# A change to a kernel

A Trainium2 kernel in Tile. Each change is traced through the code before it is run; then its result is given, and at the end why.

## The inputs

From the reference program:

~~~python
D_MODEL = 2048
BATCH = 1
SEQ = 256
DEPTH = 2
CHUNK = 64
N_META = 16
Q_BLOCK = 128
N_MIXERS = 2
RMS_EPS = 1e-6
DA_HEADS = 8
DA_HEAD_DIM = D_MODEL // (2 * DA_HEADS)
DA_V_DIM = 2 * DA_HEAD_DIM
ROPE_THETA = 500000.0
ROPE_DIM = DA_HEAD_DIM // 4
POOL_WINDOWS = (2, 4, 8, 16)
POOL_GROUPS = len(POOL_WINDOWS)
POOL_GROUP_DIM = D_MODEL // POOL_GROUPS
N_ATTN_LAYERS = (DEPTH + 1) // 2
N_POOL_LAYERS = DEPTH // 2
kernel_name = "hybrid_diffattn_pool_streaming_trunk"
_drawn_inputs = setup_inputs
def setup_inputs(seed: int = 0) -> dict:
    key = jax.random.key(seed)
    ks = jax.random.split(key, 16)
    D = D_MODEL
    f = jnp.float32
    nrm = jax.random.normal
    return {
        "x": nrm(ks[0], (BATCH, SEQ, D), f),
        "meta_tokens": nrm(ks[1], (N_META, D), f),
        "pre_norm_g": 1.0 + 0.05 * nrm(ks[2], (DEPTH, D), f),
        "post_norm_g": 1.0 + 0.05 * nrm(ks[3], (DEPTH, D), f),
        "attn_w_in": nrm(ks[4], (N_ATTN_LAYERS, D, 4 * D), f) * D ** -0.5,
        "attn_w_out": nrm(ks[5], (N_ATTN_LAYERS, D, D), f) * D ** -0.5,
        "attn_lambda_q1": 0.1 * nrm(ks[6], (N_ATTN_LAYERS, DA_HEAD_DIM), f),
        "attn_lambda_k1": 0.1 * nrm(ks[7], (N_ATTN_LAYERS, DA_HEAD_DIM), f),
        "attn_lambda_q2": 0.1 * nrm(ks[8], (N_ATTN_LAYERS, DA_HEAD_DIM), f),
        "attn_lambda_k2": 0.1 * nrm(ks[9], (N_ATTN_LAYERS, DA_HEAD_DIM), f),
        "attn_subln_g": 1.0 + 0.05 * nrm(ks[10], (N_ATTN_LAYERS, DA_V_DIM), f),
        "pool_w_in": nrm(ks[11], (N_POOL_LAYERS, D, 2 * D), f) * D ** -0.5,
        "pool_w_group": nrm(ks[12], (N_POOL_LAYERS, POOL_GROUPS, POOL_GROUP_DIM, POOL_GROUP_DIM), f) * POOL_GROUP_DIM ** -0.5,
        "pool_scale": 1.0 + 0.1 * nrm(ks[13], (N_POOL_LAYERS, D), f),
        "pool_w_out": nrm(ks[14], (N_POOL_LAYERS, D, D), f) * D ** -0.5,
    }
def setup_inputs(seed=0):
    import zlib
    import numpy as np
    out = dict(_drawn_inputs(seed))
    spreads = {}
    factors = {}
    for name, (base, spread) in spreads.items():
        noise = np.random.default_rng([zlib.crc32(name.encode()), seed]).standard_normal(out[name].shape)
        drawn = base * np.exp(spread * noise) if base else spread * noise
        out[name] = __import__('jax').numpy.asarray(drawn.astype(out[name].dtype))
    for name, factor in factors.items():
        out[name] = (out[name] * factor).astype(out[name].dtype)
    return out
~~~

## The kernel

This version passes the check below.

~~~python
import math
from contextlib import ExitStack
import numpy as np
import concourse.bass as bass
import concourse.tile as tile
from concourse import mybir
from concourse._compat import with_exitstack
F32 = mybir.dt.float32
F32R = mybir.dt.float32r
AF = mybir.ActivationFunctionType
ALU = mybir.AluOpType
AX = mybir.AxisListType
P = 128
D = 2048
KT = D // P
SEQ = 256
NMETA = 16
L = SEQ + NMETA
CHUNK = 64
NH = 8
DH = 128
ROPE = 32
THETA = 500000.0
EPS = 1e-6
WINDOWS = (2, 4, 8, 16)
LAM_INIT = 0.8 - 0.6 * math.exp(-0.3 * 0)
SCALE = DH ** -0.5
MASKED = -3.0e38
FIRST = (0, 1, 16, 17)
CW = 2048
TOK = ((0, 16), (16, 144), (144, 272))
WIN = (0, 16, 144)
C_PRE0, C_PRE1, C_POST0, C_SCALE, C_SUB, C_LAM, C_END = 0, 16, 32, 48, 64, 66, 70
@with_exitstack
def trunk(ctx: ExitStack, tc: tile.TileContext, first, hT, xt, gpost1, rope, w_in, w_out, p_in, p_grp, p_out, out):
    nc = tc.nc
    dve, act, pool, pe = nc.vector, nc.scalar, nc.gpsimd, nc.tensor
    const = ctx.enter_context(tc.tile_pool(name="const", bufs=1))
    wpool = ctx.enter_context(tc.tile_pool(name="wpool", bufs=3))
    base = ctx.enter_context(tc.tile_pool(name="base", bufs=1))
    psum = ctx.enter_context(tc.tile_pool(name="psum", bufs=8, space=bass.MemoryType.PSUM))
    def bank(name):
        return psum.tile([P, 512], F32, tag="bank", name=name)
    chunks = []
    for h in range(NH):
        for t in (2 * h, 2 * h + 1, 16 + 2 * h, 17 + 2 * h, 32 + 2 * h, 33 + 2 * h):
            chunks.append(w_in[t])
    chunks += [w_in[48 + t] for t in range(KT)]
    chunks += [w_out[t] for t in range(KT)]
    order1 = []
    for t in range(KT):
        order1.append(("u", t))
        if t in (8, 11, 14):
            order1.append(("m", (8, 11, 14).index(t)))
    order1 += [("g", 0), ("g", 1), ("m", 3)] + [("g", t) for t in range(2, KT)]
    for kind, t in order1:
        chunks.append(p_in[t] if kind == "u" else p_in[16 + t] if kind == "g" else p_grp[t])
    chunks += [p_out[t] for t in range(KT)]
    NCH = len(chunks)
    raw, halves, rest = {}, {}, {}
    def load(i, parts=1):
        if i >= NCH or i in raw:
            return
        t = wpool.tile([P, CW], F32, tag="raw", name=f"raw{i}", bufs=2)
        w = CW // parts
        for q in range(parts):
            nc.sync.dma_start(t[:, q * w:(q + 1) * w], chunks[i][:, q * w:(q + 1) * w])
        raw[i] = t
    def split(i, parts=1, dst=None):
        if i >= NCH or i in halves:
            return
        load(i, parts)
        if dst is None:
            hi = wpool.tile([P, CW], F32R, tag="hi", name=f"hi{i}")
            lw = wpool.tile([P, CW], F32R, tag="lo", name=f"lo{i}")
        else:
            hi, lw = dst
        w = CW // parts
        for q in range(parts):
            s = slice(q * w, (q + 1) * w)
            act.copy(hi[:, s], raw[i][:, s])
            rest[i] = dve.tensor_tensor(out=lw[:, s], in0=raw[i][:, s], in1=hi.bitcast(F32)[:, s], op=ALU.subtract)
        halves[i] = (hi, lw)
    cur = [0]
    def fold(f, o):
        n = f.shape[1] // 2
        while n:
            dve.tensor_tensor(out=o.unsqueeze(1) if n == 1 else f[:, 0:n, :], in0=f[:, 0:n, :], in1=f[:, n:2 * n, :], op=ALU.add)
            n //= 2
    def take(ahead=True):
        i = cur[0]
        cur[0] += 1
        split(i)
        if ahead:
            split(i + 1)
            load(i + 2)
        return halves[i]
    def mm3(o, wh, wl, xh, xl, first, last):
        pe.matmul(o, wh, xh, start=first, stop=False)
        pe.matmul(o, wh, xl, start=False, stop=False)
        pe.matmul(o, wl, xh, start=False, stop=last)
    def mm2(ps, wh, wl, x, first, last):
        n = x.shape[-1]
        pe.matmul(ps[:, 0:2 * n], wh, x, start=first, stop=False, skip_group_check=not first)
        pe.matmul(ps[:, 0:n], wl, x[:, 0], start=False, stop=last)
    def busy(n):
        ps = bank("busy")
        for _ in range(n):
            pe.matmul(ps[:, 0:P], ones, ones, start=True, stop=True)
    sp = const.tile([P, C_END], F32, name="sp")
    rp = const.tile([P, 2, L], F32, name="rp")
    ones = const.tile([P, P], F32, name="ones")
    dve.memset(ones, 1.0)
    ident = const.tile([P, P], F32, name="ident")
    pool.memset(ident, 0.0)
    pool.affine_select(out=ident, in_=ident, pattern=[[-1, P]], compare_op=ALU.not_equal, fill=1.0,
                       base=0, channel_multiplier=1)
    warm = const.tile([P, 1], F32, name="warm")
    ones_r = const.tile([P, P], F32R, name="ones_r")
    pool.tensor_copy(ones_r, ones)
    mhalf = const.tile([P, 3], F32, name="mhalf")
    pool.memset(mhalf, -0.5)
    rcol0 = const.tile([P, 3], F32, name="rcol0")
    lamc = const.tile([P, 1], F32, name="lamc")
    class Norm:
        def __init__(self, sq, name, r=None, wait=False):
            self.pb = bank(f"rms_{name}")
            self.name, self.v = name, None
            self.mean(sq)
            if not wait:
                self.power(r)
        def mean(self, sq):
            c = 505 if self.v is None else 508
            for j in range(3):
                self.last = pe.matmul(self.pb[:, c + j:c + j + 1], sq[:, WIN[j]:WIN[j] + P], ones[:, 0:1], start=True, stop=True)
            v = const.tile([P, 3], F32, tag="nv", name=f"v_{self.name}_{c}", bufs=2)
            if self.v is None:
                dve.tensor_scalar(out=v, in0=self.pb[:, c:c + 3], scalar1=1.0 / D, scalar2=EPS, op0=ALU.mult, op1=ALU.add)
            else:
                dve.scalar_tensor_tensor(out=v, in0=self.pb[:, c:c + 3], scalar=1.0 / D, in1=self.v, op0=ALU.mult, op1=ALU.add)
            self.v = v
        def power(self, r=None):
            self.r = r if r is not None else const.tile([P, 3], F32, tag="nr", name=f"r_{self.name}")
            pool.tensor_tensor(out=self.r, in0=self.v, in1=mhalf, op=ALU.pow)
        def spread(self):
            for j, (a, b) in enumerate(TOK):
                self.last = pe.matmul(self.pb[:, a:b], self.r[:, j:j + 1].broadcast_to([P, P]), ident[:, 0:b - a], start=True, stop=True)
            return self.pb[:, 0:L]
    r0 = const.tile([P, L], F32, name="r0")
    xs = base.tile([P, 2, KT, L], F32R, tag="xs", name="xs")
    xh, xl = xs[:, 0], xs[:, 1]
    busy(7)
    x0 = ExitStack()
    xp = x0.enter_context(tc.tile_pool(name="xp", bufs=1))
    sq0 = const.tile([P, L], F32, tag="sq", name="sq0")
    NF = len(FIRST)
    pks = xp.tile([P, C_END + KT * (L + NF * P)], F32, name="pk")
    pk = pks[:, C_END:].rearrange("p (k c) -> p k c", k=KT)
    fhi = base.tile([P, KT, NF, P], F32R, tag="os", name="fhi")
    flo = (base.tile([P, KT // 2, NF, P], F32R, tag="big", name="flo0"), xp.tile([P, KT // 2, NF, P], F32R, name="flo1"))
    ends = [0, C_END + L + P] + [C_END + k * (L + NF * P) for k in (1, 2, 3, 4, 6, 8, 10, 12, 14, 16)]
    for i, (a, b) in enumerate(zip(ends, ends[1:])):
        (act if i in (1, 3) else nc.sync).dma_start(pks[:, a:b], first[:, a:b])
    act.square(warm, ones[:, 0:1])
    pool.tensor_copy(sp, pks[:, 0:C_END])
    load(NF)
    nc.sync.dma_start(rp, rope)
    load(NF + 1)
    acc0 = [bank(f"pq{i}") for i in range(NF + 2)]
    halves[NF] = (wpool.tile([P, CW], F32R, tag="hi", name="hi4"), wpool.tile([P, CW], F32R, tag="lo", name="lo4"))
    def split_part(i, s):
        hi, lw = halves[i]
        act.copy(hi[:, s], raw[i][:, s])
        dve.tensor_tensor(out=lw[:, s], in0=raw[i][:, s], in1=hi.bitcast(F32)[:, s], op=ALU.subtract)
    def run_part(i, a, n):
        for k in range(a, a + n):
            mm3(acc0[i][:, 0:L], halves[i][0][:, k * P:(k + 1) * P], halves[i][1][:, k * P:(k + 1) * P],
                xh[:, k, :], xl[:, k, :], k == 0, k == KT - 1)
    def square0(k):
        act.square(pk[:, k, 0:L], pk[:, k, 0:L])
    for k in range(KT):
        hi, lw = fhi[:, k], flo[k // 8][:, k % 8]
        for i, n in ((0, 1), (1, NF - 1)) if k == 0 else ((0, NF),):
            w = pk[:, k, L + i * P:L + (i + n) * P].rearrange("p (i c) -> p i c", c=P)
            act.copy(hi[:, i:i + n], w)
            dve.tensor_tensor(out=lw[:, i:i + n], in0=w, in1=hi.bitcast(F32)[:, i:i + n], op=ALU.subtract)
            if i == 0:
                g = pks[:, C_PRE0 + k:C_PRE0 + k + 1]
                act.activation(xh[:, k, :], pk[:, k, 0:L], AF.Copy, scale=g)
                dve.scalar_tensor_tensor(out=xl[:, k, :], in0=pk[:, k, 0:L], scalar=g, in1=xh.bitcast(F32)[:, k, :],
                                         op0=ALU.mult, op1=ALU.subtract)
        for i in range(NF):
            o = acc0[i][:, 0:L]
            pe.matmul(o, hi[:, i], xh[:, k, :], start=k == 0, stop=False)
            pe.matmul(o, lw[:, i], xh[:, k, :], start=False, stop=False)
            pe.matmul(o, hi[:, i], xl[:, k, :], start=False, stop=k == KT - 1)
        if k >= 8:
            square0(k - 8)
        if k >= KT - 2:
            split_part(NF, slice((k - KT + 2) * (CW // 2), (k - KT + 3) * (CW // 2)))
    load(NF + 2)
    s8 = pk[:, :, 0:L]
    fold(s8[:, 0:8], s8[:, 0])
    for k in range(8, KT):
        square0(k)
    fold(s8[:, 8:KT], s8[:, 8])
    t = dve.tensor_tensor(out=sq0, in0=s8[:, 0], in1=s8[:, 8], op=ALU.add)
    with tc.issue_after(t.ins):
        split(NF + 1)
    load(NF + 3)
    run_part(NF, 0, 8)
    norm0 = Norm(sq0, "pre0", rcol0)
    run_part(NF, 8, 5)
    r0c = dve.tensor_copy(r0, norm0.spread())
    dve.tensor_tensor(out=rp[:, 0, :], in0=rp[:, 0, :], in1=r0, op=ALU.mult)
    dve.tensor_tensor(out=rp[0:ROPE, 1, :], in0=rp[0:ROPE, 1, :], in1=r0[0:ROPE, :], op=ALU.mult)
    lp = const.tile([P, 2], F32, name="lp")
    dve.tensor_tensor(out=lp, in0=sp[:, C_LAM:C_LAM + 2], in1=sp[:, C_LAM + 2:C_LAM + 4], op=ALU.mult)
    run_part(NF, 13, 3)
    with tc.issue_after(r0c.ins):
        split(NF + 2)
    psl = bank("psl")
    pe.matmul(psl[:, 0:2], ones, lp, start=True, stop=True)
    le = const.tile([P, 2], F32, name="le")
    act.activation(le, psl[:, 0:2], AF.Exp)
    dve.scalar_tensor_tensor(out=lamc, in0=le[:, 0:1], scalar=LAM_INIT, in1=le[:, 1:2], op0=ALU.add, op1=ALU.subtract)
    run_part(NF + 1, 0, KT)
    x0.close()
    l0 = ExitStack()
    att = l0.enter_context(tc.tile_pool(name="att", bufs=1))
    os_ = base.tile([P, 2, KT, L], F32R, tag="os", name="os")
    oh, ol = os_[:, 0], os_[:, 1]
    on = base.tile([P, KT, L], F32, tag="big", name="on")
    ssb = att.tile([P, NH, L], F32, name="ssb")
    sub = const.tile([P, 2], F32, name="sub")
    dve.tensor_scalar(out=sub, in0=sp[:, C_SUB:C_SUB + 2], scalar1=1.0 - LAM_INIT, scalar2=None, op0=ALU.mult)
    def proj(ps, n0, n1, rh, rl, mid=None, at=KT // 2):
        wh, wl = take()
        for k in range(KT):
            mm3(ps[:, 0:n1 - n0], wh[:, k * P:(k + 1) * P], wl[:, k * P:(k + 1) * P],
                rh[:, k, n0:n1], rl[:, k, n0:n1], k == 0, k == KT - 1)
            if mid and k == at:
                mid()
    SWAP = [(i + ROPE // 2) % ROPE for i in range(ROPE)]
    class Head:
        pass
    def qk_evac(hd, i, ps):
        dve.tensor_tensor(out=hd.qk[:, i, :], in0=ps[:, 0:L], in1=rp[:, 0, :], op=ALU.mult)
        dve.stream_shuffle(hd.sw[:, i, :], ps[0:ROPE, 0:L], SWAP)
    def qk_split(hd, s):
        dve.tensor_tensor(out=hd.sw[:, s, :], in0=hd.sw[:, s, :],
                          in1=rp[0:ROPE, 1:2, :].broadcast_to([ROPE, 2, L]), op=ALU.mult)
        dve.tensor_tensor(out=hd.qk[0:ROPE, s, :], in0=hd.qk[0:ROPE, s, :], in1=hd.sw[:, s, :], op=ALU.add)
        act.copy(hd.qkh[:, s, :], hd.qk[:, s, :])
        hd.done = dve.tensor_tensor(out=hd.qkl[:, s, :], in0=hd.qk[:, s, :], in1=hd.qkh.bitcast(F32)[:, s, :], op=ALU.subtract)
    def v_evac(hd, j, ps):
        act.copy(hd.vT[:, j, :], ps[:, 0:L])
    vA = att.tile([96, 256], F32R, name="vA")
    tA = att.tile([96, L], F32R, name="tA")
    pool.memset(vA.bitcast(F32), 0.0)
    pool.memset(tA.bitcast(F32), 0.0)
    def v_turn(hd):
        pA, pB = bank(f"vA{hd.h}"), bank(f"vB{hd.h}")
        for j in range(2):
            pe.transpose(pB[:, j * P:(j + 1) * P], hd.vT[:, j, 16:144], ident)
            pe.transpose(pB[:, 256 + j * P:256 + (j + 1) * P], hd.vT[:, j, 144:272], ident)
            pe.transpose(pA[:, j * P:(j + 1) * P], hd.vT[:, j, 0:P], ident)
        hd.vh = att.tile([P, 2, 256], F32R, name=f"vh{hd.h}", tag="vh")
        hd.vl = att.tile([P, 2, 256], F32R, name=f"vl{hd.h}", tag="vl")
        for j in range(2):
            r = rcol0[:, j + 1:j + 2]
            act.activation(hd.vh[:, j, :], pB[:, 256 * j:256 * j + 256], AF.Copy, scale=r)
            dve.scalar_tensor_tensor(out=hd.vl[:, j, :], in0=pB[:, 256 * j:256 * j + 256], scalar=r,
                                     in1=hd.vh.bitcast(F32)[:, j, :], op0=ALU.mult, op1=ALU.subtract)
        r = rcol0[0:NMETA, 0:1]
        for o in (0, 32):
            act.activation(vA[o:o + NMETA, :], pA[0:NMETA, 0:256], AF.Copy, scale=r)
        dve.scalar_tensor_tensor(out=vA[64:64 + NMETA, :], in0=pA[0:NMETA, 0:256], scalar=r,
                                 in1=vA.bitcast(F32)[0:NMETA, :], op0=ALU.mult, op1=ALU.subtract)
    def scores(hd, mid=None):
        h = hd.h
        hd.a = []
        for b, (q0, q1) in enumerate(TOK):
            nk, nq = q1, q1 - q0
            if b == 0:
                ps = bank(f"s{h}_0")
                pe.matmul(ps[:, 0:64], hd.qm.rearrange("p m t k -> p (m t k)"),
                          hd.qs[:, :, 2:4, 0:NMETA].rearrange("p t m k -> p m t k"), start=True, stop=True)
                s0 = att.tile([NMETA, 2, NMETA], F32, name=f"s0_{h}", tag="s0")
                for m in range(2):
                    c, r = 32 * m, 64 * m
                    dve.tensor_copy(s0[:, m, :], ps[r:r + NMETA, c:c + NMETA])
                    dve.tensor_tensor(out=s0[:, m, :], in0=s0[:, m, :], in1=ps[r:r + NMETA, c + NMETA:c + 2 * NMETA], op=ALU.add)
                    dve.tensor_tensor(out=s0[:, m, :], in0=s0[:, m, :], in1=ps[r + 32:r + 32 + NMETA, c:c + NMETA], op=ALU.add)
                S = [s0[:, m, :] for m in range(2)]
            else:
                pss = [bank(f"s{h}_{b}_{m}") for m in range(2)]
                S = []
                for m in range(2):
                    o = pss[m][:, 0:nk]
                    qs, ks = slice(q0, q0 + P), slice(0, nk)
                    if b == 1:
                        mm2(pss[m], hd.qkh[:, m, qs], hd.qkl[:, m, qs], hd.qs[:, :, 2 + m, ks], True, True)
                    else:
                        pe.matmul(o, hd.qkh[:, m, qs], hd.qkh[:, 2 + m, ks], start=True, stop=False)
                        pe.matmul(o, hd.qkh[:, m, qs], hd.qkl[:, 2 + m, ks], start=False, stop=False)
                        pe.matmul(o, hd.qkl[:, m, qs], hd.qkh[:, 2 + m, ks], start=False, stop=True)
                    S.append(o)
            mx = att.tile([P, 2], F32, name=f"mx{h}_{b}", tag=f"mx{b}")
            e = att.tile([P, 2, nk], F32, name=f"e{h}_{b}", tag=f"e{b}")
            if b == 0:
                dve.reduce_max(mx[0:nq, :], s0, axis=AX.X)
            elif b == 2:
                for m in range(2):
                    dve.memset(pss[m][0:CHUNK, nk - CHUNK:nk], MASKED)
                    dve.reduce_max(mx[:, m:m + 1], S[m], axis=AX.X)
            else:
                for m in range(2):
                    act.copy(e[:, m, :], pss[m][:, nk:2 * nk])
                    dve.tensor_tensor(out=e[:, m, :], in0=S[m], in1=e[:, m, :], op=ALU.add)
                S = [e[:, m, :] for m in range(2)]
                dve.memset(e[0:CHUNK, :, nk - CHUNK:nk], MASKED)
                dve.reduce_max(mx, e, axis=AX.X)
            if b == 2 and mid:
                mid()
            dve.tensor_scalar(out=mx[0:nq, :], in0=mx[0:nq, :], scalar1=-SCALE, scalar2=None, op0=ALU.mult)
            z = att.tile([P, 2], F32, name=f"z{h}_{b}", tag=f"z{b}")
            for m in range(2):
                act.activation(e[0:nq, m, :], S[m], AF.Exp, bias=mx[0:nq, m:m + 1], scale=SCALE, accum_out=z[0:nq, m:m + 1])
            dve.reciprocal(z[0:nq, :], z[0:nq, :])
            dve.tensor_tensor(out=z[0:nq, 1:2], in0=z[0:nq, 1:2], in1=lamc[0:nq, :], op=ALU.mult)
            act.activation(e[0:nq, 1, :], e[0:nq, 1, :], AF.Copy, scale=z[0:nq, 1:2])
            A = att.tile([P, max(nk, P)], F32, name=f"a{h}_{b}", tag=f"a{b}")
            dve.scalar_tensor_tensor(out=A[0:nq, 0:nk], in0=e[0:nq, 0, :], scalar=z[0:nq, 0:1], in1=e[0:nq, 1, :],
                                     op0=ALU.mult, op1=ALU.subtract)
            hd.a.append(A)
    def a_turn(hd):
        h = hd.h
        pA, pB = bank(f"aA{h}"), bank(f"aB{h}")
        pe.transpose(pB[:, 256:384], hd.a[2][:, 144:272], ident)
        pe.transpose(pB[:, 0:128], hd.a[1][:, 16:144], ident)
        pe.transpose(pB[:, 128:256], hd.a[2][:, 16:144], ident)
        pe.transpose(pA[0:NMETA, 0:16], hd.a[0][0:NMETA, 0:NMETA], ident[0:NMETA, 0:NMETA])
        pe.transpose(pA[:, 16:144], hd.a[1][:, 0:P], ident)
        pe.transpose(pA[:, 144:272], hd.a[2][:, 0:P], ident)
        hd.t = att.tile([P, 2, 384], F32R, name=f"t{h}", tag="t")
        hd.th, hd.tl = hd.t[:, 0], hd.t[:, 1]
        act.copy(hd.th, pB[:, 0:384])
        dve.tensor_tensor(out=hd.tl, in0=pB[:, 0:384], in1=hd.th.bitcast(F32), op=ALU.subtract)
        for o in (0, 64):
            act.copy(tA[o:o + NMETA, :], pA[0:NMETA, 0:L])
        dve.tensor_tensor(out=tA[32:32 + NMETA, :], in0=pA[0:NMETA, 0:L], in1=tA.bitcast(F32)[0:NMETA, :], op=ALU.subtract)
    def values(hd):
        h = hd.h
        hd.sq = att.tile([P, 2, L], F32, name=f"sq{h}", tag="e2")
        for j in range(2):
            s = slice(j * P, (j + 1) * P)
            po = bank(f"o{h}_{j}")
            pe.matmul(po[:, 0:L], vA[:, s], tA, start=True, stop=False)
            mm3(po[:, 16:272], hd.vh[:, 0, s], hd.vl[:, 0, s], hd.th[:, 0:256], hd.tl[:, 0:256], False, False)
            mm2(po[:, 144:400], hd.vh[:, 1, s], hd.vl[:, 1, s], hd.t[:, :, 256:384], False, True)
            act.copy(hd.sq[:, j, 144:272], po[:, 272:400])
            dve.tensor_tensor(out=po[:, 144:272], in0=po[:, 144:272], in1=hd.sq[:, j, 144:272], op=ALU.add)
            act.square(hd.sq[:, j, :], po[:, 0:L])
            act.activation(on[:, 2 * h + j, :], po[:, 0:L], AF.Copy, scale=sub[:, j:j + 1])
        dve.tensor_tensor(out=hd.sq[:, 0, :], in0=hd.sq[:, 0, :], in1=hd.sq[:, 1, :], op=ALU.add)
        hd.sh = att.tile([P, 2, L], F32R, name=f"sh{h}", tag="sh")
        act.copy(hd.sh[:, 0, :], hd.sq[:, 0, :])
        dve.tensor_tensor(out=hd.sh[:, 1, :], in0=hd.sq[:, 0, :], in1=hd.sh.bitcast(F32)[:, 0, :], op=ALU.subtract)
    def sums(hd):
        ps = bank(f"sn{hd.h}")
        pe.matmul(ps[:, 0:L], ones_r, hd.sh[:, 0, :], start=True, stop=False)
        pe.matmul(ps[:, 0:L], ones_r, hd.sh[:, 1, :], start=False, stop=True)
        dve.tensor_scalar(out=ssb[:, hd.h, :], in0=ps[:, 0:L], scalar1=1.0 / (2 * DH), scalar2=EPS, op0=ALU.mult, op1=ALU.add)
    def silu_gate(g, ps):
        gs = att.tile([P, L], F32, name=f"gs{g}", tag="gs", bufs=2)
        dve.tensor_tensor(out=gs, in0=ps[:, 0:L], in1=r0, op=ALU.mult)
        act.activation(gs, gs, AF.Silu)
        return gs
    def gate(g, gs):
        dve.tensor_tensor(out=on[:, g, :], in0=on[:, g, :], in1=ssb[:, g // 2, :], op=ALU.mult)
        dve.tensor_tensor(out=on[:, g, :], in0=on[:, g, :], in1=gs, op=ALU.mult)
        act.copy(oh[:, g, :], on[:, g, :])
        dve.tensor_tensor(out=ol[:, g, :], in0=on[:, g, :], in1=oh.bitcast(F32)[:, g, :], op=ALU.subtract)
    def after_proj(slot, ps):
        h, i = divmod(slot, 6)
        if slot == 7:
            scores(heads[0], lambda: split(cur[0] + 1))
            v_turn(heads[0])
        if h < NH:
            hd = heads[h]
            if i < 4:
                qk_evac(hd, i, ps)
                if i % 2:
                    qk_split(hd, slice(i - 1, i + 1))
                if i == 1:
                    act.copy(hd.qm, hd.qs[:, :, 0:2, 0:32].rearrange("p t m k -> p m t k"))
            else:
                v_evac(hd, i - 4, ps)
        else:
            gs = silu_gate(slot - NH * 6, ps)
        ph, pi = divmod(slot - 6, 6)
        if ph == 0:
            pi = pi - 1 if pi > 1 else -1
        if 0 <= ph < NH:
            hd = heads[ph]
            if pi == 0:
                scores(hd)
                v_turn(hd)
            elif pi == 2:
                a_turn(hd)
            elif pi == 3:
                values(hd)
            elif pi == 4 + (ph == NH - 1):
                sums(hd)
                if ph >= NH - 2:
                    s = ssb[:, 0:NH - 1, :] if ph == NH - 2 else ssb[:, NH - 1:NH, :]
                    act.activation(s.rearrange("p h t -> p (h t)"), s.rearrange("p h t -> p (h t)"), AF.Sqrt)
        q, odd = divmod(slot - (NH * 6 - 1), 2)
        if 0 <= q < NH and not odd:
            dve.reciprocal(ssb[:, q, :], ssb[:, q, :])
        if h >= NH:
            gate(slot - NH * 6, gs)
    heads = [Head() for _ in range(NH)]
    cur[0] = 6
    for slot in range(NH * 6 + KT):
        if slot < NH * 6:
            h, i = divmod(slot, 6)
            hd = heads[h]
            if i == 0:
                hd.h = h
                hd.qk = att.tile([P, 4, L], F32, name=f"qk{h}", tag="qk")
                hd.qs = att.tile([P, 2, 4, L], F32R, name=f"qs{h}", tag="qs")
                hd.qkh, hd.qkl = hd.qs[:, 0], hd.qs[:, 1]
                hd.qm = att.tile([P, 2, 2, 32], F32R, name=f"qm{h}", tag="qm")
                hd.sw = att.tile([ROPE, 4, L], F32, name=f"sw{h}", tag="sw")
                hd.vT = att.tile([P, 2, L], F32, name=f"vT{h}", tag="vT")
        if slot < 6:
            ps = acc0[slot]
        else:
            ps = bank(f"p{slot}")
            proj(ps, 0, L, xh, xl)
        if slot == 0:
            i7 = cur[0] + 1
            load(i7)
            halves[i7] = (wpool.tile([P, CW], F32R, tag="hi", name=f"hi{i7}"), wpool.tile([P, CW], F32R, tag="lo", name=f"lo{i7}"))
            act.copy(halves[i7][0], raw[i7])
        elif slot == NF:
            rest[i7] = dve.tensor_tensor(out=halves[i7][1], in0=raw[i7], in1=halves[i7][0].bitcast(F32), op=ALU.subtract)
        elif slot == NF + 2:
            with tc.issue_after(heads[0].done.ins):
                split(cur[0] + 1)
        elif slot != NF + 3:
            split(cur[0] + 1)
        load(cur[0] + 2)
        with tc.issue_after(rest[cur[0]].ins):
            after_proj(slot, ps)
    l0.close()
    yg = base.tile([P, KT, L], F32, tag="big", name="yg")
    l1 = ctx.enter_context(tc.tile_pool(name="l1", bufs=1))
    h1 = l1.tile([P, KT, L], F32, tag="h1", name="h1")
    for q in range(4):
        nc.sync.dma_start(h1[:, 4 * q:4 * q + 4, :], hT[:, 4 * q:4 * q + 4, :])
    gp1 = l1.tile([P, D], F32, name="gp1")
    nc.sync.dma_start(gp1, gpost1.broadcast_to([P, D]))
    sqy = const.tile([P, L], F32, tag="sq", name="sqy")
    sqz = const.tile([P, L], F32, name="sqz")
    NS = 4
    IU = cur[0] + KT
    ms = base.tile([P, 2, 2, CW], F32R, tag="xs", name="ms")
    ht = l1.tile([P, 2, D], F32, tag="ht", name="ht")
    rcol = const.tile([P, 3], F32, name="rcol")
    norm = []
    for m in range(KT):
        ps = bank(f"py{m}")
        proj(ps, 0, L, oh, ol, (lambda: norm.append(Norm(sqy, "post0", wait=True))) if m == KT - 1 else None, KT - 3)
        if m == KT - 1:
            split(IU + 3)
            break
        t = sqy if m == 0 else l1.tile([P, L], F32, tag="tmp", name=f"sqy{m}", bufs=2)
        act.square(t, ps[:, 0:L])
        if m:
            dve.tensor_tensor(out=sqy, in0=sqy, in1=t, op=ALU.add)
        act.activation(yg[:, m, :], ps[:, 0:L], AF.Copy, scale=sp[:, C_POST0 + m:C_POST0 + m + 1])
        if m in (5, 8, 11):
            q = (5, 8, 11).index(m)
            raw[IU + q] = l1.tile([P, CW], F32, tag="rawu", name=f"rawu{q}")
            nc.sync.dma_start(raw[IU + q], chunks[IU + q])
        elif m == 13:
            load(IU + 3)
        elif m == 14:
            split(IU + 2)
        elif m in (7, 10):
            q = (7, 10).index(m)
            split(IU + q, dst=(ms[:, 0, q, :], ms[:, 1, q, :]))
    norm = norm[0]
    tb = [bank(f"yt{i}") for i in range(4)]
    def turn_y(g, j0=0, j1=4):
        q, b = divmod(g, 2)
        for j in range(j0, j1):
            i = pe.transpose(tb[g % 4][:, j * P:(j + 1) * P], yg[:, 4 * q + j, TOK[b + 1][0]:TOK[b + 1][1]], ident)
        if j1 == 4 and g < 4:
            turned(g, dve.tensor_copy if g in (1, 2) else act.copy)
        return i
    def turned(g, copy):
        q, b = divmod(g, 2)
        copy(ht[:, b, 4 * q * P:(4 * q + 4) * P], tb[g % 4])
    act.square(sqz, ps[:, 0:L])
    turn_y(0)
    t = turn_y(1, 0, 2)
    with tc.issue_after(t.ins):
        norm.mean(sqz)
    t = act.activation(yg[:, m, :], ps[:, 0:L], AF.Copy, scale=sp[:, C_POST0 + m:C_POST0 + m + 1])
    norm.power(rcol)
    with tc.issue_after(norm.last.ins):
        turn_y(1, 2, 4)
        turn_y(2)
        t = turn_y(3)
    with tc.issue_after(t.ins):
        pr = norm.spread()
        t = norm.last
    with tc.issue_after(t.ins):
        for g in range(4, 8):
            t = turn_y(g)
    hs = base.tile([P, 2, KT, L], F32R, tag="os", name="hs")
    hh, hl = hs[:, 0], hs[:, 1]
    r1 = l1.tile([P, L], F32, name="r1")
    prs = l1.tile([P, L], F32, name="prs")
    def un0(t):
        return NMETA - WINDOWS[t // 4]
    i0 = cur[0]
    cur[0] += NS
    load(i0 + NS)
    accu = [bank(f"pu{t}") for t in range(NS)]
    def u_part(t, k):
        w, n0 = halves[i0 + t], un0(t)
        mm3(accu[t][:, 0:L - n0], w[0][:, k * P:(k + 1) * P], w[1][:, k * P:(k + 1) * P],
            hh[:, k, n0:L], hl[:, k, n0:L], k == 0, k == KT - 1)
    hhs, add = [], None
    for k in range(KT):
        with (tc.issue_after(add.ins) if add else ExitStack()):
            dve.tensor_tensor(out=yg[:, k, :], in0=yg[:, k, :], in1=prs if k else pr, op=ALU.mult)
            if k == 0:
                act.copy(prs, pr)
            add = dve.tensor_tensor(out=h1[:, k, :], in0=h1[:, k, :], in1=yg[:, k, :], op=ALU.add)
        g = sp[:, C_PRE1 + k:C_PRE1 + k + 1]
        with (tc.issue_after(hhs[-1].ins) if hhs else ExitStack()):
            hhs.append(act.activation(hh[:, k, :], h1[:, k, :], AF.Copy, scale=g))
        t = dve.scalar_tensor_tensor(out=hl[:, k, :], in0=h1[:, k, :], scalar=g, in1=hh.bitcast(F32)[:, k, :],
                                     op0=ALU.mult, op1=ALU.subtract)
        if k < 4:
            with tc.issue_after(hhs[-1].ins):
                turned(4 + k, act.copy)
        for u in range(NS):
            u_part(u, k)
        if k == 9:
            with tc.issue_after(hhs[-1].ins), tc.issue_after(t.ins):
                split(cur[0], 2)
    sq1 = const.tile([P, L], F32, tag="sq", name="sq1")
    yf, hf = yg.rearrange("p k t -> p (k t)"), h1.rearrange("p k t -> p (k t)")
    for q in range(4):
        s = slice(4 * q * L, 4 * (q + 1) * L)
        with tc.issue_after(hhs[min(4 * q + 7, KT - 1)].ins):
            act.square(yf[:, s], hf[:, s])
    load(cur[0] + 1)
    with tc.issue_after(rest[cur[0]].ins):
        fold(yg, sq1)
    mx = base.tile([P, KT, SEQ], F32, tag="big", name="mx")
    zs = base.tile([P, 2, KT, SEQ], F32R, tag="xs", name="zs")
    zh, zl = zs[:, 0], zs[:, 1]
    def pooled(t, ps):
        w, n0 = WINDOWS[t // 4], un0(t)
        n = L - n0
        u = l1.tile([P, L], F32, tag="u", name=f"u{t}", bufs=2)
        dve.tensor_tensor(out=u[:, 0:n], in0=ps[:, 0:n], in1=r1[:, n0:L], op=ALU.mult)
        s, step, m = u, 1, n
        while step < w:
            s2 = l1.tile([P, L], F32, tag=f"s{step % 3}", name=f"s{t}_{step}")
            dve.tensor_tensor(out=s2[:, 0:m - step], in0=s[:, step:m], in1=s[:, 0:m - step], op=ALU.add)
            s, m, step = s2, m - step, step * 2
        df = l1.tile([P, SEQ], F32, tag="df", name=f"df{t}")
        dve.scalar_tensor_tensor(out=df, in0=s[:, m - SEQ:m], scalar=1.0 / w, in1=u[:, n - SEQ:n], op0=ALU.mult, op1=ALU.subtract)
        act.copy(zh[:, t, :], df)
        dve.tensor_tensor(out=zl[:, t, :], in0=df, in1=zh.bitcast(F32)[:, t, :], op=ALU.subtract)
    def mixing(gi):
        wh, wl = take()
        for j in range(4):
            ps = bank(f"pm{gi}_{j}")
            for k in range(4):
                c = k * 512 + j * P
                mm2(ps, wh[:, c:c + P], wl[:, c:c + P], zs[:, :, 4 * gi + k, :], k == 0, k == 3)
            m = 4 * gi + j
            sc = sp[:, C_SCALE + m:C_SCALE + m + 1]
            act.activation(mx[:, m, :], ps[:, SEQ:2 * SEQ], AF.Copy, scale=sc)
            dve.scalar_tensor_tensor(out=mx[:, m, :], in0=ps[:, 0:SEQ], scalar=sc, in1=mx[:, m, :], op0=ALU.mult, op1=ALU.add)
    def gate1(t, ps):
        gs = l1.tile([P, L], F32, tag="u", name=f"gs1_{t}", bufs=2)
        act.copy(gs[:, 0:SEQ], ps[:, SEQ:2 * SEQ])
        dve.tensor_tensor(out=gs[:, 0:SEQ], in0=ps[:, 0:SEQ], in1=gs[:, 0:SEQ], op=ALU.add)
        dve.tensor_tensor(out=gs[:, 0:SEQ], in0=gs[:, 0:SEQ], in1=r1[:, NMETA:L], op=ALU.mult)
        act.activation(gs[:, 0:SEQ], gs[:, 0:SEQ], AF.Silu)
        dve.tensor_tensor(out=mx[:, t, :], in0=mx[:, t, :], in1=gs[:, 0:SEQ], op=ALU.mult)
        act.copy(zh[:, t, :], mx[:, t, :])
        dve.tensor_tensor(out=zl[:, t, :], in0=mx[:, t, :], in1=zh.bitcast(F32)[:, t, :], op=ALU.subtract)
    i0 = NCH - 4
    late, norm1 = [], []
    for kind, t in order1:
        if kind == "u":
            if t >= NS:
                accu.append(bank(f"pu{t}"))
                proj(accu[t], un0(t), L, hh, hl, (lambda: norm1.append(Norm(sq1, "pre1"))) if t == NS + 1 else None)
                if t == NS + 1:
                    act.copy(r1, norm1[0].spread())
                    for i in range(t):
                        pooled(i, accu[i])
                if t >= NS + 1:
                    pooled(t, accu[t])
            if t == 7:
                xtok = l1.tile([P, 2, D], F32, tag="h1", name="xtok")
                for b in range(2):
                    nc.sync.dma_start(xtok[:, b, :], xt[b * P:(b + 1) * P, :])
            if t in (12, 13):
                b = t - 12
                with tc.issue_after(rest[cur[0]].ins):
                    for c in (slice(0, D // 2), slice(D // 2, D)):
                        dve.scalar_tensor_tensor(out=ht[:, b, c], in0=ht[:, b, c], scalar=rcol[:, b + 1:b + 2],
                                                 in1=xtok[:, b, c], op0=ALU.mult, op1=ALU.add)
        elif kind == "m":
            mixing(t)
        else:
            ps = bank(f"pv{t}")
            wh, wl = take()
            for k in range(KT):
                mm2(ps, wh[:, k * P:(k + 1) * P], wl[:, k * P:(k + 1) * P], hs[:, :, k, NMETA:L], k == 0, k == KT - 1)
            if t == 8:
                rawx = l1.tile([P, 2, CW], F32, tag="h1", name="rawx")
                for q in range(2):
                    raw[i0 + q] = rawx[:, q, :]
                    nc.sync.dma_start(raw[i0 + q], chunks[i0 + q])
            if t < 2:
                late.append((t, ps))
            else:
                for a_ in late:
                    gate1(*a_)
                late = []
                gate1(t, ps)
    y = base.tile([P, 2, D], F32, tag="big", name="y")
    part_s = const.tile([P, 2, 5], F32, name="part_s")
    rf = const.tile([P, 2], F32, name="rf")
    def out_mm(ps, b, kq, wh, wl, c0=0, cn=512):
        for j in range(4):
            k = 4 * kq + j
            c = slice(512 * j + c0, 512 * j + c0 + cn)
            s = slice(b * P, b * P + P)
            pe.matmul(ps, zh[:, k, s], wh[:, c], start=k == 0, stop=False)
            pe.matmul(ps, zh[:, k, s], wl[:, c], start=False, stop=False)
            pe.matmul(ps, zl[:, k, s], wh[:, c], start=False, stop=k == KT - 1)
    def out_evac(ps, b, i, c0, cn):
        junk = l1.tile([P, 512], mybir.dt.bfloat16, name=f"junk{b}_{i}", tag="junk")
        act.activation(junk[:, 0:cn], ps[:, 0:cn], AF.Square, accum_out=part_s[:, b, i:i + 1])
        def scaled():
            dve.tensor_tensor(out=y[:, b, c0:c0 + cn], in0=ps[:, 0:cn], in1=gp1[:, c0:c0 + cn], op=ALU.mult)
        return scaled
    def out_store(b, y_last):
        r = rf[:, b:b + 1]
        dve.reduce_sum(r, part_s[:, b, :], axis=AX.X)
        dve.tensor_scalar(out=r, in0=r, scalar1=1.0 / D, scalar2=EPS, op0=ALU.mult, op1=ALU.add)
        pool.tensor_tensor(out=r, in0=r, in1=mhalf[:, 0:1], op=ALU.pow)
        y_last()
        for c in (slice(0, 256), slice(256, 768), slice(768, 1280), slice(1280, D)):
            dve.scalar_tensor_tensor(out=ht[:, b, c], in0=y[:, b, c], scalar=r, in1=ht[:, b, c],
                                     op0=ALU.mult, op1=ALU.add)
            nc.sync.dma_start(out[b * P:(b + 1) * P, c], ht[:, b, c])
    es = base.tile([P, 2, 2, CW], F32R, tag="os", name="es")
    eh, el = es[:, 0], es[:, 1]
    for n in range(3):
        pst = [bank(f"pz{n}_{b}") for b in range(2)]
        for kq in range(4):
            w = take()
            for b in range(2):
                out_mm(pst[b], b, kq, *w)
            if kq == 1 and n < 2:
                q = n
                split(i0 + q, dst=(eh[:, q, :], el[:, q, :]))
        for b in range(2):
            out_evac(pst[b], b, n, 512 * n, 512)()
    for q in range(2, 4):
        split(i0 + q)
    for b in range(2):
        for c in range(2):
            ps = bank(f"pz3_{b}_{c}")
            for kq in range(4):
                out_mm(ps[:, 0:256], b, kq, *halves[i0 + kq], 256 * c, 256)
            scaled = out_evac(ps, b, 3 + c, 1536 + 256 * c, 256)
            if c == 0:
                scaled()
        out_store(b, scaled)
def _tiles(w):
    n = w.shape[1] // P
    return np.ascontiguousarray(w.reshape(KT, P, n, P).transpose(2, 1, 0, 3)).reshape(n, P, CW)
def _cols(v):
    return np.ascontiguousarray(np.asarray(v).reshape(-1, P).T)
def _rope_consts():
    pos = np.arange(L, dtype=np.float32)
    inv = np.float32(THETA) ** (-np.arange(0, ROPE, 2, dtype=np.float32) / np.float32(ROPE))
    ang = (pos[:, None] * inv[None, :].astype(np.float32)).astype(np.float32)
    c, s = np.cos(ang).T.astype(np.float32), np.sin(ang).T.astype(np.float32)
    r = np.zeros((P, 2, L), np.float32)
    r[:, 0] = 1.0
    r[0:ROPE, 0] = np.concatenate([c, c])
    r[0:ROPE, 1] = np.concatenate([-s, s])
    return r
def kernel(x, meta_tokens, pre_norm_g, post_norm_g, attn_w_in, attn_w_out, attn_lambda_q1, attn_lambda_k1,
           attn_lambda_q2, attn_lambda_k2, attn_subln_g, pool_w_in, pool_w_group, pool_scale, pool_w_out):
    import concourse.bacc as bacc
    from concourse.bass_utils import run_bass_kernel_spmd
    A = np.asarray
    h = np.concatenate([A(meta_tokens), A(x)[0]], axis=0)
    hT = np.ascontiguousarray(h.T.reshape(KT, P, L).transpose(1, 0, 2))
    w_in = _tiles(A(attn_w_in)[0])
    small = np.concatenate([
        _cols(A(pre_norm_g)[0]), _cols(A(pre_norm_g)[1]), _cols(A(post_norm_g)[0]), _cols(A(pool_scale)[0]),
        _cols(A(attn_subln_g)[0]), _cols(A(attn_lambda_q1)[0]), _cols(A(attn_lambda_q2)[0]),
        _cols(A(attn_lambda_k1)[0]), _cols(A(attn_lambda_k2)[0])], axis=1)
    arrays = {
        "first": np.ascontiguousarray(np.concatenate([small, np.concatenate(
            [hT] + [w_in[c].reshape(P, KT, P) for c in FIRST], axis=2).reshape(P, -1)], axis=1)),
        "hT": hT,
        "xt": np.ascontiguousarray(A(x)[0]),
        "gpost1": np.ascontiguousarray(A(post_norm_g)[1:2]),
        "rope": _rope_consts(),
        "w_in": w_in,
        "w_out": _tiles(A(attn_w_out)[0]),
        "p_in": _tiles(A(pool_w_in)[0]),
        "p_grp": np.ascontiguousarray(A(pool_w_group)[0].reshape(4, 4, P, 512).transpose(0, 2, 1, 3)).reshape(4, P, CW),
        "p_out": np.ascontiguousarray(
            A(pool_w_out)[0].reshape(4, 4, P, 4, 512).transpose(3, 0, 2, 1, 4)).reshape(16, P, CW),
    }
    nc = bacc.Bacc("TRN2", target_bir_lowering=False, num_devices=1, dynamic_dma_scratch_size=1024)
    args = [nc.dram_tensor(f"in_{n}", a.shape, mybir.dt.from_np(a.dtype), kind="ExternalInput").ap()
            for n, a in arrays.items()]
    args.append(nc.dram_tensor("out_0", (SEQ, D), F32, kind="ExternalOutput").ap())
    with tile.TileContext(nc) as tc:
        trunk(tc, *args)
    r = run_bass_kernel_spmd(nc, [{f"in_{n}": a for n, a in arrays.items()}], core_ids=[0])
    return r.results[0]["out_0"].reshape(1, SEQ, D)
~~~

## The check

Each version is built for the chip and then run in the instruction-level simulator with its race detector on. The run must end, and the outputs must be finite and agree with the reference within bounds. A version can fail by a data race, a semaphore race, a deadlock, NaN or inf, wrong values, a read of memory that it has not written, or a refusal by the build. The simulator fills memory that was never written with NaN and refuses most reads of bytes that still belong to an earlier tile. Tile gives a tile its slot at its first write; tiles of one tag take their slots in the order in which the code first writes them, while other ready work may be reordered; a deadlock over slots is found when the kernel is built.

## Change 1, to the kernel above

~~~diff
--- before.py
+++ after.py
@@ -159,8 +159,10 @@
     fhi = base.tile([P, KT, NF, P], F32R, tag="os", name="fhi")
     flo = (base.tile([P, KT // 2, NF, P], F32R, tag="big", name="flo0"), xp.tile([P, KT // 2, NF, P], F32R, name="flo1"))
     ends = [0, C_END + L + P] + [C_END + k * (L + NF * P) for k in (1, 2, 3, 4, 6, 8, 10, 12, 14, 16)]
-    for i, (a, b) in enumerate(zip(ends, ends[1:])):
-        (act if i in (1, 3) else nc.sync).dma_start(pks[:, a:b], first[:, a:b])
+    for a, b in zip(ends, ends[1:]):
+        if a == ends[3]:
+            pool.tensor_copy(pks[:, a:a + 1], pks[:, 0:1])
+        nc.sync.dma_start(pks[:, a:b], first[:, a:b])
     act.square(warm, ones[:, 0:1])
     pool.tensor_copy(sp, pks[:, 0:C_END])
     load(NF)
@@ -647,6 +649,8 @@
     y = base.tile([P, 2, D], F32, tag="big", name="y")
     part_s = const.tile([P, 2, 5], F32, name="part_s")
     rf = const.tile([P, 2], F32, name="rf")
+    rm = const.tile([P, 2], F32, name="rm")
+    diag = const.tile([P, P], F32, name="diag")
     def out_mm(ps, b, kq, wh, wl, c0=0, cn=512):
         for j in range(4):
             k = 4 * kq + j
@@ -661,13 +665,26 @@
         def scaled():
             dve.tensor_tensor(out=y[:, b, c0:c0 + cn], in0=ps[:, 0:cn], in1=gp1[:, c0:c0 + cn], op=ALU.mult)
         return scaled
+    def out_mean(b, n):
+        dve.reduce_sum(rm[:, b:b + 1], part_s[:, b, 0:n], axis=AX.X)
+        dve.tensor_scalar(out=rm[:, b:b + 1], in0=rm[:, b:b + 1], scalar1=1.0 / D, scalar2=EPS, op0=ALU.mult, op1=ALU.add)
     def out_store(b, y_last):
+        i = 3 + b
         r = rf[:, b:b + 1]
-        dve.reduce_sum(r, part_s[:, b, :], axis=AX.X)
-        dve.tensor_scalar(out=r, in0=r, scalar1=1.0 / D, scalar2=EPS, op0=ALU.mult, op1=ALU.add)
-        pool.tensor_tensor(out=r, in0=r, in1=mhalf[:, 0:1], op=ALU.pow)
+        act.activation(r, part_s[:, b, i:i + 1], AF.Sqrt, scale=1.0 / D, bias=rm[:, b:b + 1])
         y_last()
-        for c in (slice(0, 256), slice(256, 768), slice(768, 1280), slice(1280, D)):
+        dve.reciprocal(r, r)
+        if b:
+            c = slice(0, 512)
+            po = [bank(f"po{q}")[:, 0:256] for q in range(2)]
+            for q in range(2):
+                pe.matmul(po[q], ident, ht[:, b, 256 * q:256 * q + 256], start=True, stop=False)
+            act.activation(diag, ident, AF.Copy, scale=r)
+            for q in range(2):
+                pe.matmul(po[q], diag, y[:, b, 256 * q:256 * q + 256], start=False, stop=True)
+                act.copy(ht[:, b, 256 * q:256 * q + 256], po[q])
+            act.dma_start(out[b * P:(b + 1) * P, c], ht[:, b, c])
+        for c in (slice(512, 768), slice(768, 1280), slice(1280, 1792), slice(1792, D)) if b else (slice(0, 512), slice(512, 1280), slice(1280, D)):
             dve.scalar_tensor_tensor(out=ht[:, b, c], in0=y[:, b, c], scalar=r, in1=ht[:, b, c],
                                      op0=ALU.mult, op1=ALU.add)
             nc.sync.dma_start(out[b * P:(b + 1) * P, c], ht[:, b, c])
@@ -687,12 +704,16 @@
     for q in range(2, 4):
         split(i0 + q)
     for b in range(2):
-        for c in range(2):
+        n = 512 >> b
+        for c in range(0, 512, n):
             ps = bank(f"pz3_{b}_{c}")
             for kq in range(4):
-                out_mm(ps[:, 0:256], b, kq, *halves[i0 + kq], 256 * c, 256)
-            scaled = out_evac(ps, b, 3 + c, 1536 + 256 * c, 256)
-            if c == 0:
+                out_mm(ps[:, 0:n], b, kq, *halves[i0 + kq], c, n)
+            i = 3 + c // n
+            if i == 3 + b:
+                out_mean(b, i)
+            scaled = out_evac(ps, b, i, 1536 + c, n)
+            if i < 3 + b:
                 scaled()
         out_store(b, scaled)
 def _tiles(w):
~~~

### Trace

1. The hunks, in order.
 - Input DMAs: all slices of `pks` go out on `nc.sync`. Before the slice starting at `ends[3]`, GpSimd copies `pks[:, 0:1]` into `pks[:, a:a + 1]`.
 - New `const` tiles: `rm` [P, 2] and `diag` [P, P], both F32.
 - `out_mean(b, n)`: reduces `part_s[:, b, 0:n]` into `rm`, then scales it and adds EPS.
 - `out_store`: the pow on `pool` is replaced by Sqrt on ACT plus a DVE reciprocal. For b = 1, columns 0:512 go through two PSUM banks `po0`, `po1`, `diag`, ACT copies and a DMA issued from ACT. The remaining column slices change.
 - Last loop: b = 0 uses one 512-wide bank, b = 1 two 256-wide ones.

2. Input DMAs. `ends` is 0, 470, 854, 1638, 2422, and so on up to 12614. At trip 3, a = 1638. The Pool copy reads column 0, written by DMA 0 over 0:470, and writes column 1638, which DMA 3 (1638:2422) then overwrites. Could DMA 3 land before the copy and leave a wrong value there? Both touch the same tile column, so the copy is RAW on DMA 0 and DMA 3 is WAW on the copy; Tile makes those waits from its access history. The Trainium skill warns that DMAs through one queue are not ordered, but the wait here is on semaphores and not on queue order. Readers of column 1638 see DMA 3 as the last writer.

3. Does that wait close a cycle? The sync queue stops at DMA 3 until Pool has copied, and Pool waits for DMA 0, already issued ahead on the same queue. Pool's earlier work is `ident`, `affine_select`, `ones_r` (needs the DVE memset of `ones`) and `mhalf`; none needs a later DMA. `load(NF)` and `rope` at most queue behind DMA 3. No cycle. The removed ACT issues carried no wait that another line used.

4. Space, in bytes per partition, each tile rounded up to 32.
 - `const` before: sp 288, rp 2176, ones/ident/ones_r 1536, warm/mhalf/rcol0/lamc 128, nv 64, nr 32, r0/sq/sqz 3264, lp/le/sub 96, rcol 32, part_s 64, rf 32: 7712. With `rm` 32 and `diag` 512: 8256.
 - `wpool`: 2 × 8192 + 6 × 8192 = 65536.
 - `base`: xs 34816, os 34816, big 17408 = 87040.
 - `xp`: `pks` 12614 × 4 = 50456, rounded 50464, plus `flo1` 16384 = 66848.
 - Sum 227680. The 224 KiB partition is 229376; less the 1024 scratch the kernel asks for, 228352. There remain 672 bytes. In the later phase `l1` holds about 61 KB, less than `xp`. The sum fits, with a thin margin that depends on nothing else being reserved beyond a few hundred bytes.

5. Indices of the last loop. b = 0: `n = 512`, c = 0 only, i = 3; 3 == 3 + 0, so `out_mean(0, 3)` reads columns 0..2, written by `out_evac` for n = 0, 1, 2. Then column 3 is written and `scaled` is left for `out_store`, which uses i = 3. Column 4 of b = 0 is never written; is it read? `out_mean` stops at 3 and Sqrt reads 3:4, so no. b = 1: `n = 256`, c = 0 gives i = 3, no mean, and 3 < 4 calls `scaled()`. c = 256 gives i = 4: `out_mean(1, 4)` reads columns 0..3, all written, then column 4 is written. `out_store` uses i = 4.

6. Weight slices: `512 * j + c` with width n covers j = 3, c = 0: 1536:2048 at n = 512. One matmul output of 512 fp32 is one whole bank, the limit the Trainium skill's PSUM page states. y columns are 1536 + c: 1536:2048 for b = 0, 1536:1792 and 1792:2048 for b = 1. The gain `gp1` uses the same columns. `junk` is 512 wide.

7. The statistic: Sqrt of `part_s[i] / D + rm`, with rm = sum(others)/D + EPS, is the root of the full mean plus EPS; the reciprocal then equals the former power −0.5. The Trainium skill's ScalarE page gives `func(scale * in + bias)` and allows a per-partition bias operand. Its advice for rsqrt is reciprocal and Sqrt, and the shipped Sqrt error is tens of ULP, harmless here. Does `accum_out` on ACT followed by a Sqrt read on ACT go stale? Tile records the write of that column and places the semaphore.

8. The b = 1 PE path. `po[q]` first gets `ident.T @ ht`, start True, then `diag.T @ y`, start False. diag[k, m] = ident[k, m] · r[k], so the sum is ht + r·y, matching the DVE formula. The two groups are open together, but in two separate bank tiles, so neither `first_mm` clears the other's bits. All operands are F32 in SBUF and N = 256. `y[:, 1, 0:512]` was written when n = 0 evacuated; `ht[:, 1, 0:512]` holds the combined value since u trip 13. `diag` is written over all 128 × 128 before its read.

9. WAR on `ht`: `act.copy` overwrites columns the ident matmul reads. The copy depends on the second matmul into `po[q]`, later on PE, and matmuls finish in program order; Tile also tracks the pair. The ACT copy cannot meet PE in that bank, since it waits for the closing matmul, and `po1` is another bank.

10. Slots of tag `bank`: six pz0..pz2, then `pz3_0_0`, `pz3_1_0`, `pz3_1_256`, `po0`, `po1`: eleven over eight slots. `po0` is the tenth and `po1` the eleventh, so two and then three of the earlier banks must have been released; the squares and y evacuations of the six come earlier and do not need `po`. No slot cycle.

11. Output coverage. b = 0: 0:512, 512:1280, 1280:2048. b = 1: 0:512 from the ACT queue, then 512:768, 768:1280, 1280:1792, 1792:2048. Full and disjoint, so DMAs on two queues write different DRAM bytes. An ACT-issued plain DMA is HWDGE, legal, and waits for both copies into `ht`. `y_last` writes y before the final slice is read.

12. Weighing: indices, values, orders and operands all close. The riskiest new access is the accumulation into `po[q]` followed by the copy over `ht`; it closes with `start=False, stop=True` in a bank of its own and the tracked dependency. The only residue is the thin SBUF margin of step 4. The forecast is that the version passes.

Verdict before the run: it passes the check (chance of passing: 85 in 100).

### Result

The version passed the check. It also gave the right result on a Trainium2 chip.

## Why change 1 passed

A near version read memory that it had not written, or went out of bounds:

~~~text
RuntimeError: Attempt to read data for sbuf tensor pk_97 (id: 18) accessed memory that's uninitialized
~~~

From that version to this one:

~~~diff
--- before.py
+++ after.py
@@ -160,6 +160,7 @@
     flo = (base.tile([P, KT // 2, NF, P], F32R, tag="big", name="flo0"), xp.tile([P, KT // 2, NF, P], F32R, name="flo1"))
     ends = [0, C_END + L + P] + [C_END + k * (L + NF * P) for k in (1, 2, 3, 4, 6, 8, 10, 12, 14, 16)]
-    pool.tensor_copy(pks[:, ends[3]:ends[3] + 1], pks[:, 0:1])
     for a, b in zip(ends, ends[1:]):
+        if a == ends[3]:
+            pool.tensor_copy(pks[:, a:a + 1], pks[:, 0:1])
         nc.sync.dma_start(pks[:, a:b], first[:, a:b])
     act.square(warm, ones[:, 0:1])
~~~

The place most easily broken is the added Pool copy, `pool.tensor_copy(pks[:, a:a + 1], pks[:, 0:1])`. It reads column 0 of `pks`, which only the first input DMA (slice 0:470) writes. The guard `if a == ends[3]:` places it after the DMAs at 0, 470 and 854 have been traced. Tile's dependency record therefore has a writer for column 0, and the copy waits for it. The fourth DMA, 1638:2422, is traced later and overwrites column 1638, so readers get the input.

The near version differs only in having that copy before the loop. No line had then written column 0. The DMA to it could only become a later writer, ordered behind the read. Its message names `pk_97`, the tile `name="pk"`, as uninitialised memory being read, and this copy is the line that differs.

The rule is from the code and Tile's tracking: a read depends only on writes traced before it.

The output tail holds too. `out_mean(b, i)` reads only columns already written. Each `po` bank is opened by `start=True, stop=False` and closed by `start=False, stop=True`. The copy into `ht` follows the closing matmul.

The trace in hindsight. The forecast was right. Step 2 decided it: "makes those waits from its access history" names the copy's dependency on DMA 0 and DMA 3's on the copy, which is the line the near version broke. Step 12 ranked the `po` accumulation above it. The recount agrees: 227680 bytes against 228352 leaves 672, `ends[3]` is 1638, and eleven banks pass through eight slots. Step 4 rested on a guess that nothing else is reserved beyond a few hundred bytes; the build and the chip run settle it, as the kernel fits. The chip run gave the right result.

To carry over. When a small copy is added beside a loop of input DMAs, check that the DMA writing its source comes earlier in program order, since the tracked wait exists only for writes already traced.
